# A change to a kernel

A Trainium2 kernel in Tile. Each change is traced through the code before it is run; then its result is given, and at the end why.

## The inputs

From the reference program:

~~~python
D_MODEL = 1024
BATCH = 1
SEQ = 128
DEPTH = 1
DEC_BATCH = 1
DEC_SEQ = 1024
PAST_LEN = 128
GRID_W = 64
HEAD_DIM = 64
WIDTH_A = D_MODEL // 2
N_HEADS_A = WIDTH_A // HEAD_DIM
WIN_R = 8
WIN_C = 16
WIDTH_B = D_MODEL // 4
N_GROUPS_B = 4
GROUP_B = WIDTH_B // N_GROUPS_B
WIDTH_C = D_MODEL // 4
POOL_WINDOWS = (2, 4, 8, 16)
GROUP_C = WIDTH_C // len(POOL_WINDOWS)
Q_BLOCK = 128
EPS = 1e-6
NEG_INF = -1e30
BASE_W = 4 * WIDTH_A + 2 * WIDTH_B + 2 * WIDTH_C
IN_WIDTH = BASE_W + 3 * D_MODEL
SPLIT_POINTS = (WIDTH_A, 2 * WIDTH_A, 3 * WIDTH_A, 4 * WIDTH_A,
                4 * WIDTH_A + WIDTH_B, 4 * WIDTH_A + 2 * WIDTH_B,
                4 * WIDTH_A + 2 * WIDTH_B + WIDTH_C, BASE_W,
                BASE_W + D_MODEL, BASE_W + 2 * D_MODEL)
kernel_name = 'hybrid_natten_fnet_pool_diffusion_step'
_drawn_inputs = setup_inputs
def setup_inputs(seed: int = 0) -> dict:
    key = jax.random.key(seed)
    ks = jax.random.split(key, 20)
    def nrm(k, shape, s):
        return jax.random.normal(k, shape, jnp.float32) * s
    return {
        'x_prompt': nrm(ks[0], (BATCH, SEQ, D_MODEL), 1.0),
        'x_sample': nrm(ks[1], (DEC_BATCH, DEC_SEQ, D_MODEL), 1.0),
        'cache_k': nrm(ks[2], (DEC_BATCH, DEPTH, N_HEADS_A, PAST_LEN, HEAD_DIM), 1.0),
        'cache_v': nrm(ks[3], (DEC_BATCH, DEPTH, N_HEADS_A, PAST_LEN, HEAD_DIM), 1.0),
        'c': nrm(ks[4], (DEC_BATCH, D_MODEL), 1.0),
        'c_ctx': nrm(ks[5], (D_MODEL,), 1.0),
        'norm_g': 1.0 + nrm(ks[6], (DEPTH, D_MODEL), 0.02),
        'w_ada': nrm(ks[7], (DEPTH, D_MODEL, 3 * D_MODEL), 0.5 * D_MODEL ** -0.5),
        'b_ada': nrm(ks[8], (DEPTH, 3 * D_MODEL), 0.01),
        'w_in': nrm(ks[9], (DEPTH, D_MODEL, IN_WIDTH), D_MODEL ** -0.5),
        'q_norm_g': 1.0 + nrm(ks[10], (DEPTH, HEAD_DIM), 0.02),
        'k_norm_g': 1.0 + nrm(ks[11], (DEPTH, HEAD_DIM), 0.02),
        'rpb': nrm(ks[12], (DEPTH, N_HEADS_A, 2 * WIN_R - 1, 2 * WIN_C - 1), 0.1),
        'w_fnet': nrm(ks[13], (DEPTH, WIDTH_B, WIDTH_B), WIDTH_B ** -0.5),
        'w_pool': nrm(ks[14], (DEPTH, len(POOL_WINDOWS), GROUP_C, GROUP_C), GROUP_C ** -0.5),
        'pool_scale': 1.0 + nrm(ks[15], (DEPTH, WIDTH_C), 0.02),
        'p_a': nrm(ks[16], (DEPTH, WIDTH_A, D_MODEL), WIDTH_A ** -0.5),
        'p_b': nrm(ks[17], (DEPTH, WIDTH_B, D_MODEL), WIDTH_B ** -0.5),
        'p_c': nrm(ks[18], (DEPTH, WIDTH_C, D_MODEL), WIDTH_C ** -0.5),
        'w_o': nrm(ks[19], (DEPTH, D_MODEL, D_MODEL), D_MODEL ** -0.5),
    }
def setup_inputs(seed=0):
    import zlib
    import numpy as np
    out = dict(_drawn_inputs(seed))
    spreads = {}
    factors = {'cache_k': 8.0,
     'cache_v': 7.521,
     'norm_g': 2.832,
     'b_ada': 4.419,
     'q_norm_g': 8.0,
     'k_norm_g': 2.739,
     'rpb': 8.0,
     'pool_scale': 8.0}
    for name, (base, spread) in spreads.items():
        noise = np.random.default_rng([zlib.crc32(name.encode()), seed]).standard_normal(out[name].shape)
        drawn = base * np.exp(spread * noise) if base else spread * noise
        out[name] = __import__('jax').numpy.asarray(drawn.astype(out[name].dtype))
    for name, factor in factors.items():
        out[name] = (out[name] * factor).astype(out[name].dtype)
    return out
~~~

## The kernel

This version passes the check below. Parts that the changes do not touch are left out, as marked.

~~~python
from contextlib import ExitStack
import ml_dtypes
import numpy as np
import concourse.bass as bass
import concourse.tile as tile
from concourse import mybir
from concourse.masks import make_identity
from concourse._compat import with_exitstack
F32 = mybir.dt.float32
F32R = mybir.dt.float32r
F16 = mybir.dt.float16
BF16 = mybir.dt.bfloat16
# ... lines 13 to 16 left out
P = 128
D = 1024
KT = 8
NS = 1024
NT = 1152
CH = 384
EPS = 1e-6
KC0 = (0, 8, 24, 32)
CTYPE = (0, 1, 1, 2)
CROT = (0, 1, 2, 0)
GC0 = (16, 8, 0)
UW = 1184
# ... lines 29 to 35 stand in the diff
                y_prompt, y_sample, new_k, new_v):
    nc = tc.nc
    V, S, G, T = nc.vector, nc.scalar, nc.gpsimd, nc.tensor
    pers = ctx.enter_context(tc.tile_pool(name="pers", bufs=1))
    wctx = ctx.enter_context(ExitStack())
    wp = wctx.enter_context(tc.tile_pool(name="wp", bufs=1))
    pctx = ctx.enter_context(ExitStack())
    dr = ctx.enter_context(tc.tile_pool(name="dr", bufs=1, space=bass.MemoryType.DRAM))
    BANKS = {}
    psum = {}
    def banks(name, **counts):
        pctx.close()
        psum["pool"] = pctx.enter_context(tc.tile_pool(name=name, bufs=1, space=bass.MemoryType.PSUM, reuse_waits="tile"))
        BANKS.clear()
        BANKS.update(counts)
    banks("psa", p1=3, s=1, pt=2, po=2)
    def bank(tag, name, shape=(P, 512), dt=F32):
        return psum["pool"].tile(list(shape), dt, tag=tag, name=name, bufs=BANKS[tag])
    def split_r(raw, name):
        n = raw.shape[-1]
        hi = olp.tile([P, 512], F32R, tag="oh", name=f"oh_{name}", bufs=4)
        lo = olp.tile([P, 512], F32R, tag="ol", name=f"ol_{name}", bufs=4)
        V.tensor_copy(hi[:, :n], raw)
        V.tensor_tensor(lo[:, :n], raw, hi[:, :n].bitcast(F32), op=ALU.subtract)
        return hi, lo
    def squares(pool, raws, name):
        ss = pool.tile([P, len(raws)], F32, tag="wss", name=f"wss_{name}", bufs=3)
        for i, r in enumerate(raws):
            square(pool, ss, r, i, name)
        return ss
    def square(pool, ss, r, i, name):
        n = r.shape[-1]
        jk = pool.tile([P, 1024], BF16, tag="wjk", name=f"wjk_{name}{i}", bufs=1)
        S.activation(jk[:, :n], r, AF.Square, scale=1.0 / 16384, accum_out=ss[:, i:i + 1])
    def pow2(x):
        V.tensor_scalar(x.bitcast(I32), x.bitcast(I32), 0x7F800000, None, op0=ALU.bitwise_and)
    def scale_root(pool, pk, name):
        sc_ = pool.tile([P, 3], F32, tag="wsc", name=f"wsc_{name}", bufs=6)
        V.reduce_sum(sc_[:, 2:3], pk, axis=AX.X)
        G.tensor_scalar(sc_[:, 2:3], sc_[:, 2:3], 1e-36, None, op0=ALU.max)
        G.tensor_tensor(sc_[:, 0:1], sc_[:, 2:3], mhalf[:, 0:1], op=ALU.pow)
        return sc_
    def scale_of(pool, ss, pk, name):
        T.matmul(pk, onesp, ss, start=True, stop=True)
        sc_ = scale_root(pool, pk, name)
        pow2(sc_[:, 0:1])
        return sc_
    def inverse_of(sc_):
        V.tensor_tensor(sc_[:, 1:2], sc_[:, 0:1], shs, op=ALU.mult)
        V.reciprocal(sc_[:, 1:2], sc_[:, 1:2])
# ... lines 86 to 92 stand in the diff
            n = src.shape[-1]
# ... lines 94 to 99 stand in the diff
            square(wp, ss, r, i, name)
            yield unit
        pk = bank("po", f"pw_{name}")[:, :len(raws)]
        T.matmul(pk, onesp, ss, start=True, stop=True)
        yield unit
        sc_ = unit["sc"] = scale_root(wp, pk, name)
        unit["inv"] = sc_[:, 1:2]
        yield unit
        pow2(sc_[:, 0:1])
        if "ready" in h_scale:
            inverse_of(sc_)
        yield unit
        for i, raw in enumerate(raws):
            n = raw.shape[-1]
            hi = wp.tile([P, WU], F16, tag="wh", name=f"wh_{name}{i}", bufs=8)
            lo = wp.tile([P, WU], F16, tag="wl", name=f"wl_{name}{i}", bufs=8)
            split16(hi[:, :n], lo[:, :n], raw, sc_)
            unit["w"].append((hi, lo))
            yield unit
    def prep_pair(p):
        return prep([w1[p, i] for i in range(4)], f"q{p}")
    def prep_m(m, name):
        return prep([w3[m][:, 0:512], w3[m][:, 512:1024]], name)
    def run(g, n=99):
        r = None
        for _ in range(n):
            x = next(g, None)
            if x is None:
                break
            r = x
        return r
    def mm3(out, lh, ll, rh, rl, first, last):
        T.matmul(out, lh, rh, start=first, stop=False)
        T.matmul(out, lh, rl, start=False, stop=False)
        T.matmul(out, ll, rh, start=False, stop=last)
    ident = pers.tile([P, P], F32, name="ident")
    make_identity(nc, ident)
    id16 = pers.tile([P, P], F16, name="id16")
    V.tensor_copy(id16, ident)
    ones8 = pers.tile([8, P], F32, name="ones8")
    G.memset(ones8, 1.0)
    onesp = pers.tile([P, P], F32, name="onesp")
    G.memset(onesp, 1.0)
    shs = pers.tile([P, 1], F32, name="shs")
    svb = pers.tile([P, 1], F32, name="svb")
    vrec = pers.tile([P, 4], F32, name="vrec")
# ... lines 146 to 151 stand in the diff
    gs = pers.tile([P, KT, 2], F32, name="gs")
    sh = pers.tile([P, KT, 2], F32, name="sh")
    qgb = pers.tile([P, 64], F32, name="qgb")
    kgb = pers.tile([P, 64], F32, name="kgb")
# ... lines 156 to 166 stand in the diff
            a = slice(c * CH, (c + 1) * CH)
            hi, lo = wu["w"][k // 4]
            b = slice((k % 4) * P, (k % 4) * P + P)
            mm3(pt[:, :CH], hi[:, b], lo[:, b], hk(hh, k, a), hk(hl, k, a), k == 0, k == KT - 1)
        MORDER = (0, 1, 2, 8, 9, 4, 5, 3, 10, 11, 6, 7)
        munits = {}
        def m_ahead(i, c):
            if c == -1 and i + 2 < len(MORDER):
                munits[i + 2] = prep_m(MORDER[i + 2], f"m{i + 2}")
                run(munits[i + 2], 1)
            if i + 1 < len(MORDER) and c < 2:
                r = run(munits[i + 1], {-1: 2, 0: 3, 1: 9}[c])
                if c == 1:
                    munits[i + 1] = r
        def m_chunk(pt, wus, c):
            for k in range(KT):
                m_step(pt, wus, c, k)
        with tc.tile_pool(name="qkv", bufs=1) as qkv:
            def p1_mm(pt, t, wu, k, first, last):
                a = slice(t * P, (t + 1) * P)
                hi, lo = wu["w"][k // 2]
                b = slice((k % 2) * CH, (k % 2) * CH + CH)
                mm3(pt[:, :CH], hk(hh, k, a), hk(hl, k, a), hi[:, b], lo[:, b], first, last)
            def new_pair(p, wu):
                inv = wu["inv"]
                g = qkv.tile([P, 4, 64], F32, tag="grow", name=f"grow{p}", bufs=2)
                gs4 = qkv.tile([P, 4], F32, tag="gs4", name=f"gs4{p}", bufs=2)
                for i, (row, sc_) in enumerate(((qgb, qs_), (kgb, ks_))):
                    V.tensor_scalar(gs4[:, 2 * i:2 * i + 2], sc_[:, 2 * p:2 * p + 2], inv, None, op0=ALU.mult)
                    V.tensor_tensor(g[:, 2 * i:2 * i + 2], row.unsqueeze(1).to_broadcast([P, 2, 64]),
                                    gs4[:, 2 * i:2 * i + 2].unsqueeze(2).to_broadcast([P, 2, 64]), op=ALU.mult)
                f = qkv.tile([P, 4], F32, tag="vf", name=f"vf{p}", bufs=3)
                i8, sv, un, scv = (f[:, i:i + 1] for i in range(4))
                V.tensor_scalar(i8, inv, 0.125, None, op0=ALU.mult)
                V.tensor_tensor(sv, vrec[:, p:p + 1], inv, op=ALU.mult)
                V.tensor_tensor(sv, sv, svb, op=ALU.min)
                pow2(sv)
                V.reciprocal(un, sv)
                V.tensor_tensor(un, un, inv, op=ALU.mult)
                V.reciprocal(scv, un)
                v16 = qkv.tile([P, 9, 2, 2, 64], F16, tag="v16", name=f"v16{p}", bufs=2)
                return {"p": p, "g": g, "inv": inv, "i8": i8, "sv": sv, "un": un, "scv": scv, "v": v16, "toks": {},
                        "v16": v16.rearrange("p t h c d -> p t (h c d)")}
            steps = {"n": 0, "todo": {}, "pool": 0}
            def later(d, f, *a):
                steps["todo"].setdefault(steps["n"] + max(1, d), []).append((f, a))
            def tick():
                steps["n"] += 1
                for f, a in steps["todo"].pop(steps["n"], ()):
                    f(*a)
            def p1_done(c, t, pt, wait):
                p = c["p"]
                sq = qkv.tile([P, 256], F32, tag="sq", name=f"sq{p}_{t}", bufs=2)
                ss = qkv.tile([P, 4], F32, tag="ss", name=f"ss{p}_{t}", bufs=3)
                rs = qkv.tile([P, 4], F32, tag="rs", name=f"rs{p}_{t}", bufs=3)
                rg = qkv.tile([P, 4, 64], F32, tag="rg", name=f"rg{p}_{t}", bufs=3)
                tk = qkv.tile([P, 256], F32, tag="tk", name=f"tk{p}_{t}", bufs=3)
                t16 = qkv.tile([P, 4, 2, 64], F16, tag="tok", name=f"tok{p}_{t}", bufs=9)
                pv = pt[:, 256:384].rearrange("p (h d) -> p h d", h=2)
                tkv = tk.rearrange("p (g d) -> p g d", d=64)
                S.activation(sq, pt[:, :256], AF.Square, scale=c["i8"])
                S.activation(c["v"][:, t, :, 0, :], pv, AF.Copy, scale=c["sv"])
                if t == 8:
                    vo = qkv.tile([P, P], F32, tag="vo", name=f"vo{p}", bufs=1)
                    S.activation(vo, pt[:, 256:384], AF.Copy, scale=c["inv"])
                    nc.sync.dma_start(new_v[2 * p:2 * p + 2].rearrange("h t d -> t h d"), vo.rearrange("p (h d) -> p h d", h=2))
                def roots():
# ... lines 234 to 239 stand in the diff
                    V.tensor_tensor(tk, pt[:, :256], rg.rearrange("p g d -> p (g d)"), op=ALU.mult)
                    if t == 8:
                        nk = qkv.tile([P, 2, 64], F32, tag="nk", name=f"nk{p}", bufs=1)
                        G.tensor_tensor(nk, tkv[:, 2:4], kb_[:, 2 * p:2 * p + 2].unsqueeze(2).to_broadcast([P, 2, 64]), op=ALU.mult)
                        nc.sync.dma_start(new_k[2 * p:2 * p + 2].rearrange("h t d -> t h d"), nk)
                def first_part():
                    S.copy(t16[:, :, 0], tkv)
                def second_part():
                    V.tensor_tensor(t16[:, :, 1], tkv, t16[:, :, 0], op=ALU.subtract)
# ... lines 249 to 255 left out
            def p1_tiles(c, tiles, wu, tags, wait):
                p = c["p"]
                for t in tiles:
                    pt = bank(tags.get(t, "p1"), f"p1_{p}_{t}")
                    for k in range(KT):
                        p1_mm(pt, t, wu, k, k == 0, k == KT - 1)
                        tick()
                        if k == KT - 1:
                            p1_done(c, t, pt, wait)
                        yield
            man = ExitStack()
            man.enter_context(tc.manual_schedule())
            with tc.tile_pool(name="st", bufs=1) as st:
                sm = st.tile([44, P], F32, name="sm")
                nc.sync.dma_start(sm, smalls)
                nc.sync.dma_start(qgb, qgrow.to_broadcast([P, 64]))
                nc.sync.dma_start(kgb, kgrow.to_broadcast([P, 64]))
                wa = {}
                xt = {}
                def load_wa(i):
                    w = st.tile([P, 2, 512], F32, tag="wa", name=f"wa{i}", bufs=NWA)
# ... lines 277 to 283 stand in the diff
                T.transpose(pc[:, :44], sm, ident[:44, :44])
                V.tensor_copy(col, pc[:, :44])
                ex = st.tile([P, 16], F32, name="ex")
                S.activation(ex, col[:, 0:16], AF.Exp, scale=-1.0)
                V.tensor_scalar(ex, ex, 1.0, None, op0=ALU.add)
                V.reciprocal(ex, ex)
                V.tensor_tensor(sil[:, :, 0:2].rearrange("p k c -> p c k"), ex.rearrange("p (c k) -> p c k", c=2),
                                col[:, 0:16].rearrange("p (c k) -> p c k", c=2), op=ALU.mult)
                V.reduce_sum(pick, ident.rearrange("p (g c) -> p c g", g=4)[:, 0:2], axis=AX.X)
                xss = {}
                def xnorms(ts):
                    ss = xss[ts] = st.tile([P, 4], F32, tag="xss", name=f"xss{ts[0]}", bufs=2)
                    n = len(ts)
                    for i, t in enumerate(ts):
                        sq = st.tile([P, D], BF16, tag="xsq", name=f"xsq{t}", bufs=1)
                        S.activation(sq, xt[t], AF.Square, scale=1.0 / 32, accum_out=ss[:, i:i + 1])
                    G.tensor_scalar(ss[:, :n], ss[:, :n], EPS, None, op0=ALU.add)
                    G.tensor_tensor(ss[:, :n], ss[:, :n], mhalf[:, :n], op=ALU.pow)
                def xscale(ts):
                    for i, t in enumerate(ts):
# ... lines 304 to 323 stand in the diff
                        g = 32 * (k % 4)
                        T.matmul(pa[g:g + 32], sil[:, k], wa[i][:, q], start=(k < 4), stop=(k >= 4), tile_position=(0, g))
                ars = {}
                def ada_row(b):
                    ars[b] = st.tile([P, 512], F32, tag="ar", name=f"ar{b}", bufs=1)
                    S.copy(ars[b], pas[b])
                def ada_end(b):
                    ar = ars[b]
                    pb = bank("po", f"pb{b}")
                    for j in range(4):
                        T.matmul(pb[:, 2 * j:2 * j + 2], ar[:, j * P:(j + 1) * P], pick, start=True, stop=True)
                    pbv = pb[:, :8].rearrange("p (j c) -> p j c", c=2)
                    kk = slice(2 * b, 2 * b + 2)
                    bsh = col[:, 24 + 2 * b:26 + 2 * b].unsqueeze(2).to_broadcast([P, 2, 2])
                    bsc = col[:, 32 + 2 * b:34 + 2 * b].unsqueeze(2).to_broadcast([P, 2, 2])
                    ng = col[:, 16 + 2 * b:18 + 2 * b].unsqueeze(2).to_broadcast([P, 2, 2])
                    V.tensor_tensor(sh[:, kk, :], pbv[:, 0:2], bsh, op=ALU.add)
                    V.tensor_tensor(gs[:, kk, :], pbv[:, 2:4], bsc, op=ALU.add)
                    V.tensor_scalar(gs[:, kk, :], gs[:, kk, :], 1.0, None, op0=ALU.add)
                    V.tensor_tensor(gs[:, kk, :], gs[:, kk, :], ng, op=ALU.mult)
                def scale_h():
                    ab = st.tile([P, 4], F32, name="ab")
                    V.tensor_reduce(ab[:, 0:1], gs.rearrange("p k c -> p (k c)"), axis=AX.X, op=ALU.max, apply_absolute_value=True)
# ... lines 347 to 358 stand in the diff
                    V.tensor_scalar(hm, pb2[:, :2], 1e-18, 1.0 / 8192, op0=ALU.max, op1=ALU.mult)
# ... lines 360 to 379 stand in the diff
                    pv = bank("po", "pvm")
                    T.transpose(pv[:4, :P], vm, ident)
                    vg = st.tile([4, 1], F32, name="vg")
                    V.tensor_reduce(vg, pv[:4, :P], axis=AX.X, op=ALU.max)
                    V.tensor_scalar(vg, vg, 1e-30, 1.0 / 8192, op0=ALU.max, op1=ALU.mult)
                    V.reciprocal(vg, vg)
                    vd = st.tile([4, 4], F32, name="vd")
                    V.tensor_scalar(vd, ident[:4, :4], vg, None, op0=ALU.mult)
                    pvs = bank("po", "pvs")
                    T.matmul(pvs[:, :4], ones8[:4], vd, start=True, stop=True)
                    V.tensor_copy(vrec, pvs[:, :4])
                def head_scales(kall):
                    km = st.tile([64, 8], F32, name="km")
                    V.tensor_reduce(km, kall.rearrange("p a h t -> p (a h) t"), axis=AX.X, op=ALU.max, apply_absolute_value=True)
                    gm = st.tile([8, 2], F32, name="gm")
                    V.tensor_reduce(gm[:, 0:1], kgb[:8, :], axis=AX.X, op=ALU.max, apply_absolute_value=True)
                    pkm = bank("po", "pkm")
                    T.transpose(pkm[:8, :64], km, ident[:64, :64])
                    V.tensor_reduce(gm[:, 1:2], pkm[:8, :64], axis=AX.X, op=ALU.max)
                    V.tensor_scalar(gm[:, 0:1], gm[:, 0:1], 8.0, 8192.0, op0=ALU.mult, op1=ALU.max)
                    V.tensor_tensor(gm[:, 0:1], gm[:, 0:1], gm[:, 1:2], op=ALU.max)
                    V.tensor_scalar(gm[:, 0:1], gm[:, 0:1], 1.0 / 8192, None, op0=ALU.mult)
                    kd = st.tile([8, 8], F32, name="kd")
                    V.tensor_scalar(kd, ident[:8, :8], gm[:, 0:1], None, op0=ALU.mult)
                    pks = bank("po", "pks")
                    T.matmul(pks[:, :8], ones8, kd, start=True, stop=True)
# ... lines 406 to 492 stand in the diff
            with tc.tile_pool(name="at", bufs=1, reuse_waits="tile") as at:
                mk = at.tile([P, 6, 12, 32], BF16, name="mk")
                def load_bias(c, hd):
                    p = c["p"]
                    g = at.tile([P, 1008], F32, tag="gt", name=f"gt{p}_{hd}", bufs=3)
                    src = bass.AP(tensor=rpbp.tensor, offset=(2 * p + hd) * 23 * 63,
                                  ap=[[63, 8], [1, 16], [1, 993]])
                    nc.sync.dma_start(g[:, :993], src)
                    c["gt"][hd] = g
                def pair_loads(c):
# ... lines 503 to 507 left out
                    ka = at.tile([P, 2, 1280], F16, tag="ka", name=f"ka{p}", bufs=2)
                    kb = at.tile([P, 2, 1280], F16, tag="kb", name=f"kb{p}", bufs=2)
                    c.update(kr=kr, vr=vr, ka=ka, kb=kb, q=[], bias={}, yt={}, vw=[], gt={})
                    load_bias(c, 0)
                def cached_k(c, hd):
                    p = c["p"]
                    kh = at.tile([P, P], F16, tag="kh", name=f"kh{p}{hd}", bufs=2)
                    kl = at.tile([P, P], F16, tag="kl", name=f"kl{p}{hd}", bufs=2)
                    f = ks_[:, 2 * p + hd:2 * p + hd + 1]
                    S.activation(kh, c["kr"][:, hd], AF.Copy, scale=f)
                    def rest():
                        V.scalar_tensor_tensor(kl, c["kr"][:, hd], f, kh, op0=ALU.mult, op1=ALU.subtract)
# ... lines 520 to 571 left out
                def windows(c):
                    for w in range(4):
                        t_ = at.tile([P, 4, 256], F16, tag="vw", name=f"vw{c['p']}_{w}", bufs=6)
                        for i in range(4):
                            r0 = (i % 2) * 64 + KC0[w]
                            nc.sync.dma_start(t_[i * 32:(i + 1) * 32], c["v16"][r0:r0 + 32, i // 2:8:2, :])
                        c["vw"].append(t_)
                def bias_tile(c, p, hd, rb, ct):
                    key = (hd, rb, ct)
                    if key not in c["bias"]:
                        b = at.tile([P, 16, 32], F32, tag="bias", name=f"bias{p}_{hd}_{rb}_{ct}", bufs=4)
# ... lines 583 to 586 left out
                        c0 = GC0[ct]
# ... lines 588 to 596 left out
                def stage_a(it):
# ... lines 598 to 611 left out
                    r0 = 0 if rb == 0 else 4
# ... lines 613 to 628 left out
                def stage_c(it):
# ... lines 630 to 633 left out
                    pts = it["pts"] = at.tile([P, 2, 512], F16, tag="pts", name=f"pts{tag}", bufs=2)
                    S.copy(pts[:, 0, :n], pt[:, :n])
                def stage_c2(it):
                    n, pts = it["n"], it["pts"]
                    V.tensor_tensor(pts[:, 1, :n], it["pt"][:, :n], pts[:, 0, :n], op=ALU.subtract)
                def stage_d(it):
# ... lines 640 to 645 left out
                    po = bank("po", f"po{tag}")
# ... lines 647 to 739 left out
                            gen = p1_tiles(c, (8, 5, 6, 7), wu0, {8: "pt", 5: "po", 6: "p1", 7: "p1"}, 8)
# ... lines 741 to 805 left out
        TW = dict(reuse_waits="tile")
# ... lines 807 to 820 left out
        with ExitStack() as bctx:
# ... lines 822 to 825 left out
            def p_raw(n, pool):
                br, m = PSEQ[n]
                c0, w = {"c": (6, 256), "b": (4, 256), "a": (0, 512)}[br]
                if pool is pf:
                    raw = pool.tile([P, 256], F32, name=f"or{n}")
                else:
                    raw = pool.tile([P, 512], F32, tag="or", name=f"or{n}", bufs=4)
# ... lines 833 to 842 left out
                V.scalar_tensor_tensor(dst, pz[:, :CH], wu["inv"], dst, op0=ALU.mult, op1=ALU.mult)
# ... lines 844 to 848 left out
            with ExitStack() as cctx:
# ... lines 850 to 863 left out
                def two(pool, src, shape, name, tag, lo_eng=V):
                    hi = pool.tile(shape, F32R, tag=tag + "h", name=name + "h", bufs=1)
                    lo = pool.tile(shape, F32R, tag=tag + "l", name=name + "l", bufs=1)
# ... lines 867 to 980 left out
                HALVES = dict(oe=(2, 256, dse, 256), ee=(3, 0, dce, 258), oo=(2, 256, dso, 256), eo=(2, 0, dco, 256))
# ... lines 982 to 1001 left out
                def over_channels(name, fh, fl):
                    nl, w0 = HALVES[name][:2]
# ... lines 1004 to 1013 left out
                def over_positions(name, ah, al):
                    nl, w0, const, ncol = HALVES[name]
# ... lines 1016 to 1081 left out
            olp = actx.enter_context(tc.tile_pool(name="olp", bufs=1, **TW))
# ... lines 1083 to 1089 left out
            PK = {"c": (2, 3), "b": (0, 1), "a": (0, 1, 2, 3)}
# ... lines 1091 to 1094 left out
            def p_chunk(n, c, pool):
                br, m = PSEQ[n]
                hi, lo = punits[n]
# ... lines 1098 to 1100 left out
                ks = PK[br]
# ... lines 1102 to 1113 left out
            def combos(k, q):
# ... lines 1115 to 1123 left out
                def first(n_, d):
# ... lines 1125 to 1157 left out
            with tc.tile_pool(name="gp", bufs=1, **TW) as gp:
# ... lines 1159 to 1231 left out
        w2 = w2ctx.enter_context(tc.tile_pool(name="w2", bufs=1, side="right", **TW))
        gw = w2ctx.enter_context(tc.tile_pool(name="gw", bufs=1, side="right", **TW))
# ... lines 1234 to 1236 left out
        def gate_load(n):
            pr, bi = units[n]
            br = "cba"[bi]
            raws = []
            for i in (0, 1):
                raw = w2.tile([P, 1024], F32, tag="rw", name=f"rw_{br}{pr}{i}", bufs=6)
# ... lines 1243 to 1252 left out
        def weights_gen(n):
# ... lines 1254 to 1258 left out
            def split_unit(raw, name):
                hi = gw.tile([P, 512], F16, tag="wgh", name=f"wgh_{name}", bufs=5)
                lo = gw.tile([P, 512], F16, tag="wgl", name=f"wgl_{name}", bufs=5)
# ... lines 1262 to 1283 left out
        with actx:
            with tc.tile_pool(name="pa", bufs=1, **TW) as pa_pool:
# ... lines 1286 to 1310 left out
        gx = ctx.enter_context(tc.tile_pool(name="gx", bufs=1, **TW))
# ... lines 1312 to 1316 left out
        def wo_unit(n, k, pool, bufs):
            hi = pool.tile([P, 512], F32R, tag="woh", name=f"woh{n}{k}", bufs=bufs)
            lo = pool.tile([P, 512], F32R, tag="wol", name=f"wol{n}{k}", bufs=bufs)
            raw = gx.tile([P, 512], F32, tag="wor", name=f"wor{n}{k}", bufs=4)
# ... lines 1321 to 1333 left out
        for n, (pr, bi) in enumerate(units):
            br = "cba"[bi]
            n_ = f"{br}{pr}"
            inv = gunits[n]["sc"][:, 1:2]
# ... lines 1338 to 1356 left out
            for i in range(7):
# ... lines 1358 to 1381 left out
                if i == 0:
                    p1 = cx(f"p1{n_}")
# ... lines 1384 to 1399 left out
    with tc.tile_pool(name="fo", bufs=1, side="right", **TW) as fo:
# ... lines 1401 to 1438 left out
def _constants():
    f8 = np.float64
    mask = np.full((P, 6, 12, 32), 1e30, np.float32)
    for rb in range(2):
        for ct, cb in ((0, 0), (1, 1), (2, 3)):
            for qr in range(8):
                r = rb * 8 + qr
                rs = min(max(r - 4, 0), 8)
# ... lines 1447 to 1481 left out
    return dict(masks=mask.reshape(P, -1).astype(ml_dtypes.bfloat16), dftch=dch.reshape(P, -1).astype(f), dce=dce.astype(f),
                dco=dco.astype(f), dso=dso.astype(f), dse=dse.astype(f), dpr=dpr.astype(f), poolw=pw_.astype(f),
                pooledge=pe.reshape(P, -1).astype(f))
# ... lines 1485 to 1497 left out
    wa = a["w_ada"][0].reshape(KT, P, 3, 4, 256)
# ... lines 1499 to 1521 left out
def kernel(**inputs):
# ... lines 1523 to 1530 left out
    for name in _INS:
        a = _np.ascontiguousarray(laid[name])
        arrays[f"in_{name}_dram"] = a
        args.append(nc.dram_tensor(f"in_{name}_dram", a.shape, _mybir.dt.from_np(a.dtype), kind="ExternalInput").ap())
    for i, (shape, dtype) in enumerate(_OUTS):
        dt = _mybir.dt.from_np(_np.dtype(dtype))
        args.append(nc.dram_tensor(f"out_{i}_dram", shape, dt, kind="ExternalOutput").ap())
# ... lines 1538 to 1542 left out
~~~

## The check

Each version is built for the chip and then run in the instruction-level simulator with its race detector on. The run must end, and the outputs must be finite and agree with the reference within bounds. A version can fail by a data race, a semaphore race, a deadlock, NaN or inf, wrong values, a read of memory that it has not written, or a refusal by the build. The simulator fills memory that was never written with NaN and refuses most reads of bytes that still belong to an earlier tile. Tile gives a tile its slot at its first write; tiles of one tag take their slots in the order in which the code first writes them, while other ready work may be reordered; a deadlock over slots is found when the kernel is built.

## Change 1, to the kernel above

~~~diff
--- before.py
+++ after.py
@@ -29,7 +29,8 @@
 UOFF = (8, 8 + 1024 + 16)
 WU = 768
 NR = 6
-NWA = 6
+NWA = 4
+NE = 5 * P
 @with_exitstack
 def mixer_layer(ctx: ExitStack, tc: tile.TileContext, xs, xp, smalls, qgrow, kgrow, bgate, wss, wgate, w1, w3, pw, wo,
                 kctx, vctx, rpbp, wfnet, wpool, masks, dftch, dce, dco, dso, dse, dpr, poolw, pooledge,
@@ -86,7 +87,7 @@
     def split16(hi, lo, raw, sc_):
         S.activation(hi, raw, AF.Copy, scale=sc_[:, 0:1])
         V.scalar_tensor_tensor(lo, raw, sc_[:, 0:1], hi, op0=ALU.mult, op1=ALU.subtract)
-    def prep(pieces, name):
+    def prep(pieces, name, halves=False):
         unit = {"w": []}
         raws = []
         for i, src in enumerate(pieces):
@@ -94,6 +95,9 @@
             raw = wp.tile([P, WU], F32, tag="wr", name=f"wr_{name}{i}", bufs=NR)
             nc.sync.dma_start(raw[:, :n], src)
             raws.append(raw[:, :n])
+            if halves and i == 1:
+                yield unit
+        unit["raws"] = raws
         yield unit
         ss = wp.tile([P, len(raws)], F32, tag="wss", name=f"wss_{name}", bufs=3)
         for i, r in enumerate(raws):
@@ -146,6 +150,8 @@
     h_scale = {}
     mhalf = pers.tile([P, 4], F32, name="mhalf")
     G.memset(mhalf, -0.5)
+    eighth = pers.tile([P, 1], F32, name="eighth")
+    G.memset(eighth, 0.125)
     col = pers.tile([P, 44], F32, name="col")
     sil = pers.tile([P, KT, 32], F32, name="sil")
     pick = pers.tile([P, 2], F32, name="pick")
@@ -156,11 +162,8 @@
     qs_ = pers.tile([P, 8], F32, name="qs_")
     ks_ = pers.tile([P, 8], F32, name="ks_")
     kb_ = pers.tile([P, 8], F32, name="kb_")
-    with tc.tile_pool(name="hp", bufs=1, side="right") as hp:
+    with ExitStack() as hctx:
         hh, hl = [], []
-        for i in range(2):
-            hh.append(hp.tile([P, 4, NT], F16, name=f"hh{i}"))
-            hl.append(hp.tile([P, 4, NT], F16, name=f"hl{i}"))
         def hk(z, k, a):
             return z[k // 4][:, k % 4, a]
         def m_step(pt, wu, c, k):
@@ -234,6 +237,8 @@
                     V.reduce_sum(ss, sq.rearrange("p (g d) -> p g d", d=64), axis=AX.X)
                     G.tensor_scalar(rs, ss, EPS, None, op0=ALU.add)
                     G.tensor_tensor(rs, rs, mhalf, op=ALU.pow)
+                    if "gi" in c:
+                        G.tensor_scalar(rs, rs, c["gi"], None, op0=ALU.mult)
                     G.tensor_tensor(rg, c["g"], rs.unsqueeze(2).to_broadcast([P, 4, 64]), op=ALU.mult)
                     V.scalar_tensor_tensor(c["v"][:, t, :, 1, :], pv, c["sv"], c["v"][:, t, :, 0, :], op0=ALU.mult, op1=ALU.subtract)
                 def normed():
@@ -277,7 +282,7 @@
                     nc.sync.dma_start(w, wss[i // 4][:, 2 * (i % 4):2 * (i % 4) + 2])
                     wa[i] = w
                 def load_x(t):
-                    xt[t] = st.tile([P, D], F32, tag="xt", name=f"xt{t}", bufs=6)
+                    xt[t] = st.tile([P, D], F32, tag="xt", name=f"xt{t}", bufs=5)
                     nc.sync.dma_start(xt[t], xs[t * P:(t + 1) * P, :] if t < 8 else xp)
                 V.memset(sil, 0.0)
                 pc = bank("po", "pc")
@@ -304,20 +309,25 @@
                         V.tensor_scalar(xt[t], xt[t], xss[ts][:, i:i + 1], None, op0=ALU.mult)
                 early = 5
                 ebank = ["p1", "p1", "p1", "s", "pt"]
-                XG = ((0, 1, 2), (3, 4, 5), (6, 7, 8))
                 xT = st.tile([P, KT, NT], F32, name="xT")
-                def x_group(ts):
-                    n = len(ts) * P
-                    for k in range(KT):
-                        pt = bank(("s", "pt", "s")[k % 3], f"xt{k}_{ts[0]}")
-                        for i, t in enumerate(ts):
-                            T.transpose(pt[:, i * P:(i + 1) * P], xt[t][:, k * P:(k + 1) * P], ident)
-                        (V.tensor_copy if k % 2 == 0 else S.copy)(xT[:, k, ts[0] * P:ts[0] * P + n], pt[:, :n])
+                nx = [0]
+                def x_group(ts, tags):
+                    n = len(ts)
+                    kk = 2 if n == 2 else 1
+                    for k in range(0, KT, kk):
+                        pt = bank(tags[nx[0] % len(tags)], f"xt{k}_{ts[0]}")
+                        for j in range(kk):
+                            for i, t in enumerate(ts):
+                                o = (j * n + i) * P
+                                T.transpose(pt[:, o:o + P], xt[t][:, (k + j) * P:(k + j + 1) * P], ident)
+                        (V.tensor_copy if nx[0] % 2 == 0 else S.copy)(xT[:, k:k + kk, ts[0] * P:(ts[0] + n) * P],
+                                                                       pt[:, :kk * n * P].rearrange("p (a b) -> p a b", a=kk))
+                        nx[0] += 1
                 pas = {}
                 def ada_piece(i):
                     b, j = divmod(i, 4)
                     if j == 0:
-                        pas[b] = bank("p1", f"pa{b}")
+                        pas[b] = bank("po", f"pa{b}")
                     pa = pas[b]
                     for q in range(2):
                         k = 2 * j + q
@@ -347,12 +357,14 @@
                     V.tensor_reduce(ab[:, 1:2], sh.rearrange("p k c -> p (k c)"), axis=AX.X, op=ALU.max, apply_absolute_value=True)
                     V.scalar_tensor_tensor(ab[:, 2:3], ab[:, 0:1], 32.0, ab[:, 1:2], op0=ALU.mult, op1=ALU.add)
                     V.scalar_tensor_tensor(ab[:, 3:4], ab[:, 1:2], 31.0, ab[:, 2:3], op0=ALU.mult, op1=ALU.add)
+                    yield
                     pb = bank("po", "pbd")
                     T.transpose(pb[:2, :P], ab[:, 2:4], ident)
                     m1 = st.tile([2, 1], F32, name="m1h")
                     V.tensor_reduce(m1, pb[:2, :P], axis=AX.X, op=ALU.max)
                     md = st.tile([2, 2], F32, name="mdh")
                     V.tensor_scalar(md, ident[:2, :2], m1, None, op0=ALU.mult)
+                    yield
                     pb2 = bank("po", "pbs")
                     T.matmul(pb2[:, :2], ones8[:2], md, start=True, stop=True)
                     hm = st.tile([P, 2], F32, name="hm")
@@ -360,20 +372,50 @@
                     V.reciprocal(shs, hm[:, 0:1])
                     pow2(shs)
                     h_scale["ready"] = 1
-                    return hm
-                def v_bound(hm):
                     V.tensor_scalar(svb, hm[:, 1:2], shs, 4096.0, op0=ALU.mult, op1=ALU.mult)
                     V.reciprocal(svb, svb)
-                def h_full(k, eng):
-                    for a, c in ((slice(0, NS), 1), (slice(NS, NT), 0)):
-                        if eng is S:
-                            S.activation(xT[:, k, a], xT[:, k, a], AF.Identity, bias=sh[:, k, c:c + 1], scale=gs[:, k, c:c + 1])
-                        else:
-                            V.tensor_scalar(xT[:, k, a], xT[:, k, a], gs[:, k, c:c + 1], sh[:, k, c:c + 1], op0=ALU.mult, op1=ALU.add)
-                def make_h(k):
-                    a = slice(0, NT)
-                    S.activation(hk(hh, k, a), xT[:, k], AF.Copy, scale=shs)
-                    V.scalar_tensor_tensor(hk(hl, k, a), xT[:, k], shs, hk(hh, k, a), op0=ALU.mult, op1=ALU.subtract)
+                ectx = ExitStack()
+                ep = ectx.enter_context(tc.tile_pool(name="ep", bufs=1, side="right", reuse_waits="tile"))
+                ets = {}
+                def ek(k):
+                    if k not in ets:
+                        ets[k] = [ep.tile([P, NE], F32R, tag=x, name=f"{x}{k}", bufs=6) for x in ("eh", "el")]
+                    return ets[k]
+                def h_part(k, a, c, eng=V):
+                    if eng is S:
+                        S.activation(xT[:, k, a], xT[:, k, a], AF.Identity, bias=sh[:, k, c:c + 1], scale=gs[:, k, c:c + 1])
+                    else:
+                        V.tensor_scalar(xT[:, k, a], xT[:, k, a], gs[:, k, c:c + 1], sh[:, k, c:c + 1], op0=ALU.mult, op1=ALU.add)
+                def h_early(ks):
+                    for k in ks:
+                        h_part(k, slice(0, NE), 1)
+                        S.copy(ek(k)[0], xT[:, k, :NE])
+                    for k in ks:
+                        hi, lo = ek(k)
+                        V.tensor_tensor(lo, xT[:, k, :NE], hi.bitcast(F32), op=ALU.subtract)
+                def h_late(k, eng):
+                    h_part(k, slice(NE, NS), 1, eng)
+                    h_part(k, slice(NS, NT), 0, eng)
+                def make_h(k, a):
+                    S.activation(hk(hh, k, a), xT[:, k, a], AF.Copy, scale=shs)
+                    V.scalar_tensor_tensor(hk(hl, k, a), xT[:, k, a], shs, hk(hh, k, a), op0=ALU.mult, op1=ALU.subtract)
+                wr_ = {}
+                def w_split(i, raw):
+                    hi = st.tile([P, WU], F32R, tag="wrh", name=f"wrh{i}", bufs=2)
+                    lo = st.tile([P, WU], F32R, tag="wrl", name=f"wrl{i}", bufs=2)
+                    S.copy(hi, raw)
+                    V.tensor_tensor(lo, raw, hi.bitcast(F32), op=ALU.subtract)
+                    wr_[i] = hi, lo
+                def p1_r(pt, t, k, first, last):
+                    eh, el = ek(k)
+                    a = slice(t * P, (t + 1) * P)
+                    b = slice((k % 2) * CH, (k % 2) * CH + CH)
+                    hi, lo = wr_[k // 2]
+                    mm3(pt[:, :CH], eh[:, a], el[:, a], hi[:, b], lo[:, b], first, last)
+                def block(b):
+                    for k in (2 * b, 2 * b + 1):
+                        for t in range(early):
+                            p1_r(pts[t], t, k, k == 0, k == KT - 1)
                 def v_scales(vall):
                     vm = st.tile([P, 4], F32, name="vm")
                     V.tensor_reduce(vm, vall, axis=AX.X, op=ALU.max, apply_absolute_value=True)
@@ -406,87 +448,99 @@
                     V.tensor_scalar(qs_, pks[:, :8], -0.125, None, op0=ALU.mult)
                     V.reciprocal(ks_, pks[:, :8])
                     V.tensor_copy(kb_, pks[:, :8])
-                prep0 = prep_pair(0)
-                wu0 = None
-                for what in ("w0", "w1", 0, 1, 2, "w2", "w3", 3, 4, 5, "w4", "w5", "w6", "w7", 6, 7, 8, "w8", "w9", "w10", "w11"):
-                    load_x(what) if isinstance(what, int) else load_wa(int(what[1:]))
-                run(prep0, 1)
-                for i in range(12, 16):
-                    load_wa(i)
+                prep0 = prep([w1[0, i] for i in range(4)], "q0", True)
+                for what in ("w0", "w1", 0, 1, "w2", "w3", 2, 3, 4, "r", "w4", "w5", "w6", "w7", "r", 5, 6, "w8", "w9", "w10", "w11",
+                             7, 8, "w12", "w13", "w14", "w15"):
+                    if isinstance(what, int):
+                        load_x(what)
+                    elif what == "r":
+                        r0 = run(prep0, 1)
+                    else:
+                        load_wa(int(what[1:]))
+                raws = r0["raws"]
                 kall = st.tile([64, 4, 2, P], F32, tag="wa", name="kall", bufs=NWA)
                 nc.sync.dma_start(kall, kctx[:, 0:64].rearrange("a p h t -> p a h t"))
                 vall = st.tile([P, 4, P], F32, tag="wa", name="vall", bufs=NWA)
                 nc.sync.dma_start(vall, vctx[:, :, 0:P].rearrange("a p d -> p a d"))
-                ada_piece(0)
-                ada_piece(1)
-                xnorms(XG[0])
-                xscale(XG[0])
-                ada_piece(2)
-                ada_piece(3)
+                def norm(ts):
+                    xnorms(ts)
+                    xscale(ts)
+                def ada(*ps):
+                    for i in ps:
+                        ada_piece(i)
+                free = ("pt", "s", "p1")
+                ada(0, 1)
+                norm((0, 1))
+                ada(2, 3)
                 ada_row(0)
-                x_group(XG[0])
+                x_group((0, 1), free)
                 ada_end(0)
-                xnorms(XG[1])
-                xscale(XG[1])
-                ada_piece(4)
-                ada_piece(5)
-                x_group(XG[1])
-                ada_piece(6)
-                ada_piece(7)
+                norm((2, 3, 4))
+                x_group((2, 3, 4), free)
+                w_split(0, raws[0])
+                h_early((0, 1))
+                ada(4, 5, 6, 7)
                 ada_row(1)
-                xnorms(XG[2])
+                pts = [bank(ebank[t], f"p1_0_{t}") for t in range(early)]
+                block(0)
                 ada_end(1)
-                ada_piece(8)
-                xscale(XG[2])
-                x_group(XG[2])
-                for i in (9, 10, 11):
-                    ada_piece(i)
-                for k in range(4):
-                    h_full(k, (S, V)[k % 2])
+                w_split(1, raws[1])
+                h_early((2, 3))
+                norm((5, 6))
+                ada(8, 9)
+                block(1)
+                ada(10, 11)
                 ada_row(2)
+                x_group((5, 6), ("po",))
                 ada_end(2)
-                run(prep0, 4)
-                h_full(4, V)
-                h_full(5, V)
-                ada_piece(12)
+                w_split(2, raws[2])
+                h_early((4, 5))
+                norm((7, 8))
+                run(prep0, 5)
+                ada(12, 13)
+                block(2)
+                ada(14, 15)
+                ada_row(3)
                 run(prep0, 1)
-                ada_piece(13)
+                x_group((7, 8), ("po",))
+                for k in range(6):
+                    h_late(k, (S, V)[k % 2])
+                ada_end(3)
+                w_split(3, raws[3])
+                h_early((6, 7))
                 run(prep0, 1)
-                ada_piece(14)
-                run(prep0, 3)
-                ada_piece(15)
-                ada_row(3)
-                ada_end(3)
-                hm = scale_h()
-                wu0 = wu = run(prep0, 2)
-                make_h(0)
-                inverse_of(wu["sc"])
-                c0 = None
-                pts = [bank(ebank[t], f"p1_0_{t}") for t in range(early)]
-                for k in range(6):
-                    for t in range(early):
-                        p1_mm(pts[t], t, wu, k, k == 0, False)
-                    if k == 0:
-                        make_h(1)
-                        h_full(6, V)
-                    if k == 1:
-                        make_h(2)
-                        h_full(7, S)
-                    if k + 2 < KT and k > 1:
-                        make_h(k + 1)
-                    if k == 2:
-                        v_bound(hm)
-                        head_scales(kall)
-                    if k == 3:
-                        v_scales(vall)
-                    if k == 5:
-                        make_h(7)
-                        c0 = new_pair(0, wu)
+                sc = scale_h()
+                next(sc)
                 for t in range(early):
                     for k in (6, 7):
-                        p1_mm(pts[t], t, wu, k, False, k == KT - 1)
-                        tick()
-                    p1_done(c0, t, pts[t], 8)
+                        p1_r(pts[t], t, k, False, k == KT - 1)
+                    if t == 1:
+                        next(sc)
+                    if t == 3:
+                        next(sc, None)
+                ectx.close()
+                hp = hctx.enter_context(tc.tile_pool(name="hp", bufs=1, side="right", reuse_waits="tile"))
+                for i in range(2):
+                    hh.append(hp.tile([P, 4, NT], F16, name=f"hh{i}"))
+                    hl.append(hp.tile([P, 4, NT], F16, name=f"hl{i}"))
+                h_late(6, S)
+                h_late(7, V)
+                wu0 = wu = run(prep0, 4)
+                inverse_of(wu["sc"])
+                head_scales(kall)
+                v_scales(vall)
+                c0 = new_pair(0, wu)
+                gi = pers.tile([P, 1], F32, name="gi")
+                V.reciprocal(gi, wu["inv"])
+                c0e = dict(c0, gi=gi, i8=eighth, sv=c0["scv"])
+                for k in range(KT):
+                    make_h(k, slice(NE, NT))
+                for t in range(early):
+                    tick()
+                    tick()
+                    p1_done(c0e, t, pts[t], 8)
+                for k in range(KT):
+                    make_h(k, slice(0, NE))
             yT_d = dr.tile([4, P, NT], F32, name="yT_d")
             u_d = dr.tile([4, P, NT], F32, name="u_d")
             za_d = dr.tile([4, P, NT], F32, name="za_d")
~~~

### Trace

**Step 1. Hunks in diff order.**
- `NWA` goes 6 to 4, and `NE = 640` is new.
- `prep` gains `halves`, an extra yield after piece 1, and `unit["raws"]`.
- `eighth` is a new [P,1] tile in `pers`.
- `hp` no longer opens first; `hctx` holds it.
- `roots` gains a GpSimd multiply of `rs` by `c["gi"]`.
- Tag `xt` goes from 6 to 5 slots.
- `x_group` takes tags and may pack two k per bank; `pa` moves from `p1` to `po`.
- `scale_h` becomes a generator and absorbs `v_bound`.
- New: pool `ep` (tags `eh`, `el`, 6 slots each), tags `wrh`/`wrl` (2 slots each), and `h_part`, `h_early`, `h_late`, `make_h(k, a)`, `w_split`, `p1_r`, `block`.
- The driver sequence is rewritten. `hp` opens after `ep` closes, and `c0e` carries changed scales.

**Step 2. Generator counts.** `prep0` yields after raw 1, after all loads, four times for squares, then once each for matmul, `scale_root` and `pow2`, then four times for splits: 13. The driver runs 1+1 (the two "r"), 5 (squares and matmul), 1 (root), 1 (`pow2`), 4 (splits) = 13. `r0` is the result of the second, and `unit["raws"] = raws` stands before that yield. At `pow2`, `"ready"` is absent, so `inverse_of` is skipped there; the explicit `inverse_of(wu["sc"])` follows `scale_h`. It runs exactly once, with `shs` written. `scale_h` has two yields: `next(sc)`, `next(sc)` at t=1, `next(sc, None)` at t=3. The third runs `shs`, `pow2`, `svb` and ends, and its default absorbs the StopIteration.

**Step 3. Can the sync queue lock up on fewer slots?** The order is w0 w1 x0 x1 w2 w3 x2 x3 x4 raw0 raw1 w4..w7 raw2 raw3 x5 x6 w8..w11 x7 x8 w12..w15 kall vall.
- w4 needs w0 free: `ada(0, 1)` reads it and depends only on w0, w1. w7 needs `ada(2, 3)`, whose loads are ahead.
- x5, x6 need x0, x1, last read by `x_group((0, 1), free)`, ahead of anything needing x5.
- w8..w11 need `ada(4, 5, 6, 7)`. Ahead of it on TensorE are `x_group((2, 3, 4))` with x2..x4 already queued; `w_split(0)` needs raw0, also queued.
- x7, x8 need x2, x3, released by that group. w12 needs piece 8, w15 piece 11; between them stands `block(1)`, needing raw1.
- kall takes w12's place and vall w13's; both pieces need only earlier loads.

No load waits on a reader that itself wants a later load.

**Step 4. PSUM slots.** `x_group((0,1))` makes 4 tiles on pt, s, p1, pt; `(2,3,4)` makes 8 more over the three tags. All precede the first write of `pts`, which takes p1×3, s×1, pt×1. Thereafter only `po` (2) is used.
- pa1 opens at piece 4 and ends at `ada_row(1)`; pb1 follows.
- pa2 opens at piece 8 and ends at `ada_row(2)`, before the four `x_group((5, 6), ("po",))` tiles.
- The tightest point is `run(prep0, 5)`: it writes `pw_q0`, live until `scale_root`, then pa3 opens at piece 12. That is two of two. `ada_row(3)` frees pa3 and `run(prep0, 1)` frees pk before `x_group((7, 8))` asks. `ada_end(2)` ran before pk.

Demand never exceeds two.

**Step 5. Accumulation groups.** Each `pts[t]` owns a bank, with start only at k=0. `block(0)` does k=0,1; `block(1)` 2,3; `block(2)` 4,5; the last loop 6,7 with stop. PSUM clearing by a first matmul covers its own bank and quadrants (the Trainium skill, PSUM page), so ada matmuls and transposes in `po` between blocks leave these sums alone.

**Step 6. x_group indices.** With n=2, kk=2: transposes land at (2j+i)·128, four fill 512 fp32, exactly one bank. The copy views them as [P,2,256] into `xT[:, k:k+2, 256 wide]`; j is k, i is the tile. With n=3: 384 columns into [P,1,384]. The groups cover tiles 0..8 once.

**Step 7. Coverage of xT and the affine.** `h_early` transforms columns 0..639 for a k pair after the matching `ada_end`: (0,1) after 0, (2,3) after 1, (4,5) after 2, (6,7) after 3. `h_late` transforms 640..1023 with c=1 and 1024..1151 with c=0, for k 0..5 after `x_group((7, 8))`, and for 6, 7 later. Is any column transformed twice or overwritten afterwards? Groups (5,6) and (7,8) write only 640..1151, before `h_late`; no.

**Step 8. ep and wr slots.** eh6/el6 reuse k=0's slots, last read in `block(0)`; k=7 reuses k=1's. `wrh2` follows `block(0)`, `wrh3` follows `block(1)`. The operands are F32R written as F32R by `S.copy` and a VectorE subtract, and all three products in `mm3` use F32R on both sides. raw0..raw3 occupy four of six `wr` slots and stay live until the fp16 splits.

**Step 9. hp over ep.** `ectx.close()` comes after the last `p1_r`, and both pools use `reuse_waits="tile"`. First writes into hh are `make_h(k, slice(NE, NT))`, after those matmuls in code; the tile waits order them. `make_h(k, slice(0, NE))` fills the rest, so every fp16 column exists before later tiles read it.

**Step 10. Scales of the early path.** Normally pt = true/inv. Early, eh and wrh are unscaled, so pt = true.
- The square wants true/8, and `i8=eighth` gives it.
- `g` contains inv; `rs` times gi = 1/inv cancels it in `tk`.
- v: normally pt·sv = true·sv/inv; `scv` = 1/(inv/sv) = sv/inv, and `sv=c0["scv"]` matches both in the Copy and in the residual.

inv is a reciprocal of a product of powers of two, so this is exact. `c0e` copies the dict shallowly: `v`, `g`, `toks` are shared. `inv` is read only for t=8, which is not early. Lines 249 to 255 are left out; a new key stored on `c` there would miss `c0`, but the printed `toks` is a shared dict.

**Step 11. Order of producers.** `head_scales` and `v_scales` write qs_, ks_, vrec before `new_pair`; svb is written in `scale_h`. `gi` follows `inverse_of`. Each early tile still gets two `tick()` calls before `p1_done`. The GpSimd multiply has SBUF operands only and works partition by partition.

**Step 12. Space.** st: wa −8192, xt −4096, wrh/wrl +4·3072 = +12288; net 0. On the right, ep is 12·2560 = 30720, below hp's 4·9216 = 36864, and the two are not open together. pers grows by two [P,1] tiles, some 64 bytes with padding. The printed tiles sum to pers 3968 + wp 45344 + qkv 39264 + st 91072 + hp 36864 = 216512 bytes, against 216448 before. That is above the 208 KiB the Trainium skill's SBUF page calls usable (212992) but below the 224 KiB active (229376), and the passing kernel stood there already; the builder's exact ceiling is not printed, so only the 64 bytes are a new risk. Late creation of `gi` in `pers` resembles `wp` and `qkv` tiles made while `st` is open.

**Step 13. Weighing.** No fault followed from the printed lines. The riskiest new access is the write of hh/hl over ep's bytes, closed by `reuse_waits="tile"` on hp with all `p1_r` calls preceding it. The remaining doubt lies in the hidden callback lines and 64 bytes of space. The forecast is a pass.

Verdict before the run: it passes the check (chance of passing: 83 in 100).

### Result

The version passed the check. It also gave the right result on a Trainium2 chip.

## Why change 1 passed

A near version deadlocked:

~~~text
DeadlockException: Deadlock detected!
Tile pa2_375 (needed by I-376, InstMatmult from kernel.py::338) is waiting for a slot of tag 'p1' of pool 'psa' (bufs=3); all of that tag's slots are held by p1_0_0_312, p1_0_1_313, p1_0_2_314.
Tile wa12_174 (needed by I-175, InstDMACopy from kernel.py::285) is waiting for a slot of tag 'wa' of pool 'st' (bufs=4); all of that tag's slots are held by wa10_166, wa11_168, wa8_162, wa9_164.
If the tiles on a line above must be live at the same time, raise bufs= for their tag or give some of them another tag.
  line 1589, in kernel: with _tile.TileContext(nc) as tc:
~~~

From that version to this one:

~~~diff
--- before.py
+++ after.py
@@ -163,9 +163,6 @@
     ks_ = pers.tile([P, 8], F32, name="ks_")
     kb_ = pers.tile([P, 8], F32, name="kb_")
-    with tc.tile_pool(name="hp", bufs=1, side="right") as hp:
+    with ExitStack() as hctx:
         hh, hl = [], []
-        for i in range(2):
-            hh.append(hp.tile([P, 4, NT], F16, name=f"hh{i}"))
-            hl.append(hp.tile([P, 4, NT], F16, name=f"hl{i}"))
         def hk(z, k, a):
             return z[k // 4][:, k % 4, a]
@@ -331,5 +328,5 @@
                     b, j = divmod(i, 4)
                     if j == 0:
-                        pas[b] = bank("p1", f"pa{b}")
+                        pas[b] = bank("po", f"pa{b}")
                     pa = pas[b]
                     for q in range(2):
@@ -378,10 +375,11 @@
                     V.tensor_scalar(svb, hm[:, 1:2], shs, 4096.0, op0=ALU.mult, op1=ALU.mult)
                     V.reciprocal(svb, svb)
-                def wide(z):
-                    return z.rearrange("p a b -> p (a b)").bitcast(F32R)
-                EV = [(wide(hh[1]), wide(hl[1])), (wide(hh[0]), wide(hl[0]))]
+                ectx = ExitStack()
+                ep = ectx.enter_context(tc.tile_pool(name="ep", bufs=1, side="right", reuse_waits="tile"))
+                ets = {}
                 def ek(k):
-                    a = slice((k % 3) * NE, (k % 3 + 1) * NE)
-                    return [z[:, a] for z in EV[(k // 3) % 2]]
+                    if k not in ets:
+                        ets[k] = [ep.tile([P, NE], F32R, tag=x, name=f"{x}{k}", bufs=6) for x in ("eh", "el")]
+                    return ets[k]
                 def h_part(k, a, c, eng=V):
                     if eng is S:
@@ -521,4 +519,9 @@
                     if t == 3:
                         next(sc, None)
+                ectx.close()
+                hp = hctx.enter_context(tc.tile_pool(name="hp", bufs=1, side="right", reuse_waits="tile"))
+                for i in range(2):
+                    hh.append(hp.tile([P, 4, NT], F16, name=f"hh{i}"))
+                    hl.append(hp.tile([P, 4, NT], F16, name=f"hl{i}"))
                 h_late(6, S)
                 h_late(7, V)
~~~

The place most easily broken is PSUM. `pts = [bank(ebank[t], f"p1_0_{t}") for t in range(early)]` takes all three `p1` banks, and those sums stay open from `block(0)` until the `p1_done` calls. `ada(8, 9)` opens pa2 while they are live. `pas[b] = bank("po", f"pa{b}")` keeps it out of `p1`.

The near version had `bank("p1", f"pa{b}")`. Its message says pa2 waits for tag `p1`, held by p1_0_0, p1_0_1 and p1_0_2. Those sums need the later k values, whose `gs` and `sh` come from later ada rows, so they cannot finish first. Its second line follows from this: wa12 waits on wa8 to wa11, whose readers are pieces 8 to 11, and piece 8 opens pa2.

In `po` (two slots) demand fits: `pw_q0` and pa3 are the peak, and the groups (5, 6) and (7, 8) run after `ada_row(2)` and `ada_row(3)`.

The rule comes from the message and the task's slot rule. The other shown hunks, which move the early operands from `hh`/`hl` to `ep`, are not named by the message. Whether the near version had a further fault is not run.

The trace in hindsight. The forecast was right. Step 4 decided it: pa and the transposes use `po` once `pts` holds the `p1` banks, with at most two live. Step 3's slot order for `wa` and `xt` also recounts correctly.

Step 12 is false. "qkv 39264" should be 30048: `v16` is 9·2·2·64 fp16, 4608 bytes, twice 9216. So "216512 bytes, against 216448" should be 207296 against 207232, and "above the 208 KiB" is wrong: 207296 is about 5,500 below about 212,800. The build settles the space doubt.

Steps 10 and 13 leave lines 249 to 255 open; the pass settles for this check that no key stored there is missed. Step 13 named the `ep` to `hp` reuse as riskiest; the near run failed over `p1`.

To carry over. When accumulators are made to live across later phases, list every tile those phases first write under the same PSUM tag and check that a slot is free without the accumulators finishing.
